# A change to a kernel

A Trainium2 kernel in raw Bass. Each change is traced through the code before it is run; then its result is given, and at the end why.

## The inputs

From the reference program:

~~~python
D_MODEL = 1024
BATCH = 1
SEQ = 512
DEPTH = 2
GRID_W = 64
CTX_LEN = 256
EPS = 1e-6
POOL_WINDOWS = (2, 4, 8, 16)
POOL_GROUPS = len(POOL_WINDOWS)
POOL_GROUP_DIM = D_MODEL // 8
POOL_WIDTH = POOL_GROUPS * POOL_GROUP_DIM
SGU_HEADS = 4
SGU_HEAD_DIM = D_MODEL // 8
SGU_WIDTH = SGU_HEADS * SGU_HEAD_DIM
CHUNK = 128
AB_IN = 2 * POOL_WIDTH + 3 * SGU_WIDTH
AB_MIX = POOL_WIDTH + SGU_WIDTH
FNET_HEADS = 4
FNET_HEAD_DIM = D_MODEL // 8
FNET_WIDTH = FNET_HEADS * FNET_HEAD_DIM
MLA_HEADS = 8
QK_NOPE = 64
QK_ROPE = 32
V_DIM = 64
Q_LORA = D_MODEL // 4
KV_LORA = D_MODEL // 8
MLA_WIDTH = MLA_HEADS * V_DIM
CD_IN = 2 * FNET_WIDTH + Q_LORA + KV_LORA + QK_ROPE + MLA_WIDTH
CD_MIX = FNET_WIDTH + MLA_WIDTH
ROPE_AXIS = QK_ROPE // 2
ROPE_BASE = 10000.0
Q_BLOCK = 128
ALPHA = (2 * DEPTH) ** 0.25
BETA = (8 * DEPTH) ** -0.25
N_EVEN = (DEPTH + 1) // 2
N_ODD = DEPTH // 2
CHUNK_2 = 64
HEAD_DIM = 64
N_HEADS_TOTAL = D_MODEL // HEAD_DIM
N_HEADS_B = N_HEADS_TOTAL // 4
def setup_inputs(seed=0):
    out = dict(first_inputs(seed))
    for name, value in second_inputs(seed + 1).items():
        if name != "x":
            out[name + "_2"] = value
    return out
def setup_inputs(seed=0):
    import zlib
    import numpy as np
    out = dict(_drawn_inputs(seed))
    spreads = {}
    factors = {'ctx': 8.0,
     'c_ctx': 5.279,
     'ab_b_mod': 8.0,
     'ab_pool_scale': 8.0,
     'ab_sgu_b': 8.0,
     'cd_b_mod': 8.0,
     'cd_q_norm': 8.0,
     'cd_kv_norm': 8.0,
     'cd_w_q_up': 6.632,
     'diff_lambda_k1_2': 8.0,
     'rel_bias_2': 2.681}
    for name, (base, spread) in spreads.items():
        noise = np.random.default_rng([zlib.crc32(name.encode()), seed]).standard_normal(out[name].shape)
        drawn = base * np.exp(spread * noise) if base else spread * noise
        out[name] = __import__('jax').numpy.asarray(drawn.astype(out[name].dtype))
    for name, factor in factors.items():
        out[name] = (out[name] * factor).astype(out[name].dtype)
    return out
~~~

## The kernel

This version passes the check below. Parts that the changes do not touch are left out, as marked.

~~~python
from contextlib import ExitStack
import math
import numpy as np
import concourse.bass as bass
from concourse import mybir
F32 = mybir.dt.float32
F32R = mybir.dt.float32r
ACT = mybir.ActivationFunctionType
ALU = mybir.AluOpType
AX = mybir.AxisListType
P = 128
D = 1024
KT = D // P
L = 512
LC = 256
LA = L + LC
NT = L // P
NC = LC // P
# ... lines 19 to 23 left out
HALO = 8
# ... lines 25 to 29 left out
NEG = -1e30
CAP = 44.0
CW = 256
RANGES = ((0, L), (L, LC))
HALVES = ((0, L // 2), (L // 2, L // 2))
PAD_OFF = (HALO, 2 * HALO + L)
# ... lines 36 to 42 left out
LATENTS, LATENT_Q, LATENT_N = 1024, 256, 416
# ... lines 44 to 49 left out
LATE_MOD = [("ab_w_mod", c0) for c0 in range(2 * D, 3 * D, CW)] + [("cd_w_mod", c0) for c0 in range(0, 3 * D, CW)]
TAIL = 4
FAST_FROM = 2
FAST_ORDER = ((1, "A11", "a"), (6, "S2", "b"), (5, "S1", "c"), (7, "S3", "b"), (2, "A12", "a"), (3, "S4", "c"), (4, "A22", "b"))
FAST_PLACE = {"A11": 0, "A12": 1, "A22": 2, "S1": 3, "S2": 4, "S3": 5, "S4": 6}
STARTS = {0: 0, 1: 512, 3: 896, 2: 1024}
ROWS = {t: STARTS[NT - 1 - t] for t in range(NT)}
# ... lines 57 to 70 stand in the diff
    else:
        AB_STEPS.append(("split", (2, 3, 4, 5, 8, 9)[_i]))
# ... lines 73 to 80 stand in the diff
AB_MID = [(kind, g, r) for kind in ("pool", "sgu") for r in range(2) for g in range(4)]
AB_TAIL = [("norm", "ab_x", 0), ("norm", "ab_x", 1), ("turn", "ab_x", 0), ("norm", "ab_x", 2), ("turn", "ab_x", 1), ("norm", "ab_x", 3),
           ("turn", "ab_x", 2), ("turn", "ab_x", 3), ("norm", "ab_c", 0), ("norm", "ab_c", 1)]
class Signal:
    def __init__(self, sem, step=1):
        self.sem, self.step, self.count, self.values = sem, step, 0, {}
    def mark(self, event):
        self.count += self.step
        self.values[event] = self.count
        return self.sem, self.step
    def __getitem__(self, event):
        return self.sem, self.values.get(event, 1)
    def top(self):
        return self.sem, max(1, self.count, *self.values.values(), 1)
# ... lines 95 to 99 left out
class Ring:
    def __init__(self, slots):
        self.slots, self.at = list(slots), 0
    def take(self):
        self.at += 1
        return self.slots[(self.at - 1) % len(self.slots)]
    def take_pair(self):
        if self.at % 2:
            self.take()
        b = self.take()
        self.take()
        return b
# ... lines 112 to 116 left out
    for ch in (6, 0, 7, 1, 2, 3, 4, 5, 8, 9):
# ... lines 118 to 120 left out
    for ch, columns in enumerate(CD_CHUNKS):
# ... lines 122 to 142 left out
def mix_streams():
# ... lines 144 to 149 left out
    for letter, both in (("a", "band_pair"), ("d", "diff_quad")):
        single = streams[letter]
        streams[letter] = [step for i in range(0, len(single), 2) for step in [(both, *single[i][1:]), *single[i:i + 2]]]
    for letter, both, items in (("c", "band_value_pair", bands), ("g", "diff_value_pair", diffs)):
# ... lines 154 to 171 left out
    for letter, name, n in (("m", "assemble_norm", NT), ("l", "assemble_gain", NT), ("y", "out_end", NT), ("q", "square", NT - 1), ("r", "turn", NT - 1)):
# ... lines 173 to 193 left out
    at = {letter: iter([step for step in steps if engine in MIX_ENGINES[step[0]].split()]) for letter, steps in mix_streams().items()}
    order = [next(at[letter]) for letter in MIX_LETTERS[engine]]
    assert all(next(rest, None) is None for rest in at.values())
# ... lines 197 to 202 left out
def build(nc, A, out):
    ctx = ExitStack()
    names = [0]
    def sb(scope, name, shape, dt=F32):
        names[0] += 1
        return scope.enter_context(nc.sbuf_tensor(f"{name}_{names[0]}", shape, dt))
    with ctx:
        signals = []
        def signal(name, step=1):
            signals.append(Signal(ctx.enter_context(nc.semaphore(name)), step))
# ... lines 213 to 218 stand in the diff
        pool_w_landed, sgu_w_landed, sgu_b_landed = (signal(f"{n}_landed", 16) for n in ("pool_w", "sgu_w", "sgu_b"))
        pre_g_landed = signal("pre_g_landed", 16)
        count_landed, post_g_landed = signal("inv_count_landed", 16), signal("post_g_landed", 16)
        g_row_landed, b_row_landed = signal("g_row_landed", 16), signal("b_row_landed", 16)
# ... lines 223 to 226 left out
        psum_full = signal("psum_full")
        w_hi_made, silu_c_made, mod_row_made = signal("w_hi_made"), signal("silu_c_made"), signal("mod_row_made")
        scaled_act, h_hi_made, ab_kept = signal("scaled_by_act"), signal("h_hi_made"), signal("ab_kept")
# ... lines 230 to 240 left out
        scale_made, part_made, h_lo_made = signal("one_plus_scale_made"), signal("scaled_by_dve"), signal("h_lo_made")
# ... lines 242 to 254 left out
        bank_of, freed = {}, {}
        psum = ctx.enter_context(nc.psum_tensor("psum", [P, 8 * BANK], F32))
        def bank(b, n=BANK, off=0):
            return psum[:, b * BANK + off:b * BANK + off + n]
        def full(event, n=BANK, off=0):
            return bank(bank_of.get(event, 0), n, off)
        def rows(event, p0, p1, n=BANK, off=0):
# ... lines 262 to 276 left out
        main_hi = sb(ctx, "h_hi", [P, KT, L], F32R)
        main_lo = sb(ctx, "h_lo", [P, KT, L], F32R)
# ... lines 279 to 288 left out
        ctx_hi, ctx_lo = sb(ctx_parts, "ctx_hi", [P, KT, LC], F32R), sb(ctx_parts, "ctx_lo", [P, KT, LC], F32R)
# ... lines 290 to 299 left out
        mod_ab = sb(first, "mod", [P, 24, 2])
        mod_cd = sb(first, "mod_odd", [P, 24, 2])
        scale1 = sb(first, "one_plus_scale", [P, KT, 2])
# ... lines 303 to 305 left out
        ctx_scope, ab = ExitStack(), ExitStack()
        CTX = sb(ctx_scope, "CTX", [P, NC, D])
        x_turned = X[:, :, :].rearrange("p q (j n) -> p (q j) n", j=2)
        ctx_turned = CTX[:, :, :].rearrange("p q (j n) -> p (q j) n", j=4)
# ... lines 310 to 312 left out
        pooled_in = sb(ab, "pool_in", [P, 4, HALO * 3 + LA])
# ... lines 314 to 324 left out
        late_w = [t[:, 0:3, :].rearrange("p a b -> p (a b)")[:, 0:KT * CW].rearrange("p (k n) -> p k n", n=CW) for t in (u_gated, silu_ga)]
# ... lines 326 to 395 left out
        turned = {"a": [work[0], work[1]], "b": [work[2], pre_g[:, L:D]]}
# ... lines 397 to 409 left out
        values = {0: ((v_a, 0, 0, 256),), 1: ((v_a, 256, 0, P), (v_c, 0, P, P)), 2: ((v_c, P, 0, 256),), 3: ((v_b, 0, 0, 256),)}
# ... lines 411 to 414 left out
        def tokens(h, k, off, n):
            return h[0][:, k, off:off + n] if off < L else h[1][:, k, off - L:off - L + n]
        h_hi, h_lo = (main_hi, ctx_hi), (main_lo, ctx_lo)
# ... lines 418 to 456 left out
        def weights(key):
            nk, n = shape_of(CHUNK[key])
            return [t[:, 0:nk * n].rearrange("p (k n) -> p k n", k=nk) for t in split_tiles(key)]
# ... lines 460 to 480 left out
        def rows_of(hd):
            return slice(32 * ROPE_AT[hd % 4], 32 * ROPE_AT[hd % 4] + 32)
        def v_place(ch, t):
            return CW * (t % 2) if ch == 6 else 0
        def mod_turn_of(n):
# ... lines 486 to 492 stand in the diff
        work_order += [("ct", c, h) for c in range(NC) for h in range(2)]
        work_order += [("latents", t) for t in range(6)]
        work_order += [("rope", "kr"), ("rope", 0), ("rope", 1)] + [("fnet", g) for g in range(4)]
        work_order += [("attn", t) for t in range(NT)] + [("lnw", "cd", t, h) for t in range(NT) for h in range(2)]
        work_number = {event: i for i, event in enumerate(work_order)}
        def work_tile(event):
            return work[work_number[event] % 3]
        def work_free(event):
            i = work_number[event] - 3
            if i < 0:
                return consts_set["half"]
            was = work_order[i]
            if was[0] == "gb":
                return u_gated_made[was]
            if was[0] == "lnw":
                return residual[was]
            if was[0] == "latents":
                return psum_full["kvt", was[1]]
            if was[0] == "rope":
                return rope_step[was]
            return h_lo_made[was]
# ... lines 514 to 518 left out
        def sync_program(sp):
            loaded = [0]
            def raws_to(end):
                while loaded[0] < min(end + 1, len(PLAN)):
# ... lines 523 to 525 left out
                    if kind == "rows":
                        src = A[name][layer][c0:c0 + 2 * P, :]
                    elif kind == "latents":
                        src = A[name][layer][c0:c0 + L, LATENTS:LATENTS + LATENT_N]
                    elif kind == "pieces":
                        src = A[name][layer][:, c0[-1][0]:c0[-1][0] + c0[-1][1]]
                    elif name == "ab_w_in":
                        src = None
                    else:
                        src = A[name][layer][:, c0:c0 + n]
# ... lines 536 to 546 left out
                    src = A["l_ab_w_in"][c0 // CW].rearrange("p (k n) -> p k n", k=KT) if src is None else src.rearrange("(k p) n -> p k n", p=P)
                    sp.dma_start(dst, src).then_inc(*raw_landed[c % 2].mark(c))
                    loaded[0] += 1
            def mod_chunk(w, c0):
                return A["l_" + w][c0 // CW].rearrange("p (k n) -> p k n", k=KT)
            sp.dma_start(cols[:, :], A["l_columns"]).then_inc(*cols_landed.mark("all"))
            sp.dma_start(ident[:, :], A["k_ident"]).then_inc(*ident_landed.mark("all"))
            for p in range(4):
                for n in (p, p + 4):
                    sp.dma_start(mod_w[n][:, :, :], mod_chunk("ab_w_mod", n * CW)).then_inc(*mod_landed[n].mark(n))
# ... lines 557 to 570 stand in the diff
                before = m - 1 if m > 12 else m - 3
                sp.wait_ge(*psum_full["modp", 8 + before if m > 2 else 7])
                w, c0 = LATE_MOD[m]
                sp.dma_start(late_w[s], mod_chunk(w, c0)).then_inc(*late_landed[s].mark(m))
# ... lines 575 to 606 left out
            sp.wait_ge(*h_lo_made["sgu", 3, 1])
            sp.dma_start(ab_g[:, :], A["ab_ln_g"][0].partition_broadcast(P)).then_inc(*g_row_landed.mark("ab"))
            sp.dma_start(ab_b[:, :], A["ab_ln_b"][0].partition_broadcast(P)).then_inc(*b_row_landed.mark("ab"))
# ... lines 610 to 631 left out
            sp.wait_ge(*h_lo_made["attn", NT - 1])
# ... lines 633 to 646 left out
            for layer in range(DEPTH):
                for s in (("ffn", 1, layer), ("mix", layer), ("ffn", 2, layer)):
# ... lines 649 to 653 left out
                    if s[0] == "mix":
# ... lines 655 to 666 left out
                        sp.wait_ge(*weighed["sum", s, 4 * NT - 1])
# ... lines 668 to 677 left out
        def tensor_program(pe):
            holder = {}
            rot = Ring(range(8))
            def claim(b, event):
                if b in holder:
                    pe.wait_ge(*freed.get(holder[b], (psum_full.sem, 1)))
                holder[b] = event
                bank_of[event] = b
                return b
            def done(m, event):
                m.then_inc(*psum_full.mark(event))
            def mm(o, lhsT, rhs, start, stop):
                return pe.matmul(o, lhsT, rhs, start=start, stop=stop, skip_group_check=True)
            def mm3(o, st_hi, st_lo, mv_hi, mv_lo, start, stop):
                mm(o, st_hi, mv_hi, start, False)
                mm(o, st_hi, mv_lo, False, False)
                return mm(o, st_lo, mv_hi, False, stop)
# ... lines 695 to 697 left out
            def end(key):
                psum_full.values["used", key] = psum_full.count
# ... lines 700 to 711 left out
            def mod_product(n, w, b=None):
                event = ("modp", n)
                b = claim(rot.take() if b is None else b, event)
                for k in range(KT):
                    p0 = 32 * (k % 4)
                    m = mm(psum[p0:p0 + 32, b * BANK:b * BANK + CW], silu_c[:, k, :], w[:, k, :], k < 4, k > KT - 5)
                done(m, event)
            def mod_turn(n, b=None):
                event = ("modt", n)
                b = claim(rot.take() if b is None else b, event)
                pe.wait_ge(*mod_row_made[n])
                for j in range(2):
                    m = pe.transpose(bank(b, P, P * j), mod_row[mod_turn_of(n) % 2][:, j * P:(j + 1) * P], ident[:, :])
                done(m, event)
            def turn(kind, t, src, banks=None):
                for h in range(2):
                    b = claim(banks[h] if banks else rot.take(), (kind, t, h))
                    for k in range(4):
                        m = pe.transpose(bank(b, P, k * P), src[:, (4 * h + k) * P:(4 * h + k + 1) * P], ident[:, :])
                    done(m, (kind, t, h))
            def gate_row(event, mod, h, s):
                b = claim(rot.take(), event)
                pe.wait_ge(*mod_made[11 if mod is mod_ab else 23])
# ... lines 735 to 791 left out
            def keep_busy(n):
                for _ in range(n):
                    mm(bank(7, P), ones[:, :], ones[:, :], True, True)
            def first_mods(p):
# ... lines 796 to 800 left out
                for n in (p, p + 4):
                    mod_turn(n, 4 + n // 4)
            def values_part(p):
                if p < 2:
                    pe.wait_ge(*w_lo_made[("ab_in", 6), "first"] if p == 0 else w_lo_made["ab_in", 6])
                w = weights(("ab_in", 6))
                for k in (2 * p, 2 * p + 1):
                    pe.wait_ge(*h_lo_made["xs", p, k % 2])
                    for t in range(NT):
                        if k == t % 2 == 0:
                            claim(t // 2, ("v", 6, t + 1))
# ... lines 812 to 817 stand in the diff
                w = weights(("ab_in", 0))
                for j in range(2):
                    event = ("ab", 0, j, 0)
                    if p == 0:
                        claim(2 + j, event)
                    for k in (2 * p, 2 * p + 1):
                        m = mm3(full(event), w[0][:, k, j * P:(j + 1) * P], w[1][:, k, j * P:(j + 1) * P], main_hi[:, k, :], main_lo[:, k, :],
                                k == 0, k == KT - 1)
                    if p == 3:
                        done(m, event)
            pe.wait_ge(*ident_landed["all"])
# ... lines 829 to 885 stand in the diff
                    end(("ab_in", step[1]))
                    if step[1] == 7:
                        ring = rot
            mid = Ring([4, 5, 6, 7])
            def pool_group(g, r):
                off, n = RANGES[r]
                b = claim(mid.take(), ("pool", g, r))
                done(mm(bank(b, n), pool_w[:, g, :], pooled_in[:, g, PAD_OFF[r]:PAD_OFF[r] + n], True, True), ("pool", g, r))
# ... lines 894 to 899 left out
            def ab_ready(k):
                pe.wait_ge(*h_lo_made[("pool", k, 0) if k < 4 else ("sgu", k - 4, 0)])
# ... lines 902 to 951 left out
            pe.wait_ge(*h_lo_made["sgu", 3, 1])
# ... lines 953 to 988 left out
            pe.wait_ge(*h_lo_made["xo", NT - 1, 1])
            for ch in range(8):
                w = begin(("cd_in", ch))
                if ch == 4:
                    pe.wait_ge(*h_lo_made["ct", NC - 1, 1])
# ... lines 994 to 1195 left out
            def mixing(layer, before):
# ... lines 1197 to 1218 left out
                for step in MIX_ORDER["pe"]:
# ... lines 1220 to 1304 left out
                    elif kind == "stick_turn":
# ... lines 1306 to 1308 left out
                        pe.wait_ge(*stick_step["weights", s, h])
# ... lines 1310 to 1313 left out
                    elif kind == "stick_value_pair":
# ... lines 1315 to 1317 left out
                        pe.wait_ge(*stick_step["turned", s, h, 2])
                        pe.wait_ge(*stick_step["turned", s, h + 1, 2])
# ... lines 1320 to 1361 left out
        def scalar_program(act):
            def spare_free(key):
                s = key[0]
                if s == "ab_out":
                    act.wait_ge(*h_lo_made["pool", 3, 1])
# ... lines 1367 to 1369 left out
                elif s[0] == "mix":
                    act.wait_ge(*h_lo_made["stick", s, 2])
                else:
                    act.wait_ge(*psum_full["chunk", s, 2 * (slot_of[key] - 2) + 1])
            def split_hi(key):
# ... lines 1375 to 1381 left out
                act.activation(split_tiles(key)[0][:, 0:nk * n], raw[c % 2][:, 0:nk * n], ACT.Copy).then_inc(*w_hi_made.mark(key))
# ... lines 1383 to 1385 left out
            def split_first(key, rest):
                c, at = CHUNK[key], slice(2 * CW, KT * CW) if rest else slice(0, 2 * CW)
                act.wait_ge(*raw_landed[c % 2][c])
                act.activation(split_tiles(key)[0][:, at], raw[c % 2][:, at], ACT.Copy).then_inc(*w_hi_made.mark(key if rest else (key, "first")))
            def split_piece(c, i):
# ... lines 1391 to 1395 left out
                act.activation(split_tiles(key)[0][:, at], raw[CHUNK[key] % 2][:, at], ACT.Copy).then_inc(*w_hi_made.mark((key, i)))
            def copy(o, event, src, kept, name=None, func=ACT.Copy, **kw):
                act.wait_ge(*psum_full[event])
                act.activation(o, src, func, **kw).then_inc(*kept.mark(name or event))
                freed[event] = kept[name or event]
# ... lines 1401 to 1405 left out
            def mod_copy(n):
                i = mod_turn_of(n)
                if i > 1:
                    act.wait_ge(*psum_full["modt", i - 2 if i > 9 else MOD_FIRST[i - 2]])
                event = ("modp", n)
                copy(mod_row[i % 2][:, :], event, full(event, CW), mod_row_made, n)
            def turn(kind, t, hi, off, scale, shift):
# ... lines 1413 to 1426 stand in the diff
                wv = work_tile(event)[:, :].rearrange("p (k n) -> p k n", k=4)
                act.wait_ge(*part_made["sum", event])
                act.activation(tokens(hi, slice(4, 8), off, P), wv, ACT.Copy).then_inc(*h_hi_made.mark(event))
            def split_hi_of(event, o, src, ready):
                act.wait_ge(*ready)
                act.activation(o, src, ACT.Copy).then_inc(*h_hi_made.mark(event))
            def gate_copy(event, s, h):
                copy(gate_rows[:, s, h * BANK:(h + 1) * BANK], event, full(event), gate_row_made)
            def normalize(s, t, tile):
                act.wait_ge(*residual["ln_bias", s, t])
                i = {"ab_x": 0, "ab_c": 4, "cd": 6}[s] + t
                act.activation(tile, tile, ACT.Identity, scale=stat("ln", i, 14, 15), bias=stat("ln", i, 15, 16)).then_inc(*normed.mark((s, t)))
            def turn_square(s, t):
# ... lines 1440 to 1442 left out
                act.activation(wide[1][:, :], X[:, t, :], ACT.Square, scale=D ** -0.5,
                               accum_out=stat("turn", t, 0, 1)).then_inc(*squared.mark(("turn", s, t)))
            def turn_hi(s, t):
                for h in range(2):
                    event = ("rt", s, t, h)
                    act.wait_ge(*psum_full[event])
                    act.activation(main_hi[:, 4 * h:4 * h + 4, t * P:(t + 1) * P], full(event).rearrange("p (k n) -> p k n", k=4),
                                   ACT.Copy).then_inc(*h_hi_made.mark(event))
# ... lines 1451 to 1493 left out
            def features(p):
                event, k = ("xs", p, 0), 2 * p
                w = work_tile(event)
                act.wait_ge(*work_free(event))
                act.wait_ge(*scale_made["ab", p])
                act.wait_ge(*x_landed[p]["turned"])
                act.activation(w[:, :], x_turned[:, k, :], ACT.Identity, scale=scale1[:, k, 0:1], bias=mod_ab[:, k, 0:1]).then_inc(*scaled_act.mark(event))
                act.wait_ge(*scaled_act[event])
                act.activation(main_hi[:, k, :], w[:, :], ACT.Copy).then_inc(*h_hi_made.mark(event))
# ... lines 1503 to 1508 stand in the diff
                if p == 0:
                    split_first(("ab_in", 6), False)
                features(p)
                if p == 0:
# ... lines 1513 to 1531 stand in the diff
                    _, ch, j, r = step
                    off, n = RANGES[r]
                    g, event = 2 * (ch % 2) + j, ("ab", ch, j, r)
# ... lines 1535 to 1541 stand in the diff
                        copy(u_gated[:, g, off:off + n], event, full(event, n), ab_kept)
                    else:
                        act.wait_ge(*work_free(("gb", ch, j, r)))
                        copy(work_tile(("gb", ch, j, r))[:, 0:n], event, full(event, n), gb_silu, func=ACT.Silu)
            for event in AB_MID:
# ... lines 1547 to 1550 left out
                split_hi_of(event, tokens(h_hi, g + 4 * (kind == "sgu"), off, n), work_tile(event)[:, 0:n], part_made[event])
# ... lines 1552 to 1564 left out
            for ch in range(8):
# ... lines 1566 to 1569 left out
                if ch == 5:
                    for t in range(6):
                        w = work_tile(("latents", t))
                        act.wait_ge(*work_free(("latents", t)))
# ... lines 1574 to 1603 left out
            for hd in range(4):
# ... lines 1605 to 1608 left out
                if hd == 1:
                    act.wait_ge(*rope_step["rope", "kr"])
                    for i in range(4):
                        at = rows_of(i)
                        act.activation(kT[i][at, :], krT[at, :], ACT.Copy).then_inc(*keys_shared.mark(i))
# ... lines 1614 to 1682 left out
            def ffn(f, layer, before, more):
# ... lines 1684 to 1694 left out
                def hi_blocks(key, name):
                    if name == "A1":
# ... lines 1697 to 1699 left out
                        src = raw[CHUNK[key] % 2][:, :].rearrange("p (k n) -> p k n", k=KT)[:, :, 0:P]
                    else:
                        dst, src = fast_weights(key, "A22")[0], fast_block(key, 1, 1)
                    act.activation(dst, src, ACT.Copy).then_inc(*w_hi_made.mark((key, name)))
                def hi_mixed(key, name):
                    act.wait_ge(*(fast_first if name in ("S1", "S2") else fast_mixed)[key, name])
                    dst, _, src = fast_weights(key, name)
# ... lines 1707 to 1764 left out
            def mixing(layer, before):
                s = ("mix", layer)
                def put(c0, half_, off, n):
                    dst, scale = feature[c0]
# ... lines 1769 to 1777 left out
                for step in MIX_ORDER["act"]:
# ... lines 1779 to 1805 left out
                    elif kind == "diff_scores":
                        _, i, h, t = step
                        for mp in range(2):
                            w = (map1 if mp else map0)[i % 2][:, 0:(t + 1) * P]
                            act.wait_ge(*maxed["b", s, i, mp])
                            act.activation(w, w, ACT.Exp, bias=stat("diff", i, mp, mp + 1), scale=-1.0, accum_out=stat("diff", i, 2 + mp, 3 + mp)).then_inc(
# ... lines 1812 to 1818 left out
                    elif kind == "stick_log":
# ... lines 1820 to 1826 left out
                        act.activation(soft[:, :], soft[:, :], ACT.Ln, bias=1.0).then_inc(*stick_step.mark(("log", s, h)))
                    elif kind == "stick_exp":
# ... lines 1829 to 1831 left out
                        act.activation(z[:, :], z[:, :], ACT.Exp).then_inc(*stick_step.mark(("weights", s, h)))
# ... lines 1833 to 1841 left out
                    elif kind == "stick_split":
                        i = step[1]
                        act.wait_ge(*stick_step["values", s, 2 * i])
                        act.wait_ge(*stick_step["values", s, 2 * i + 1])
                        if i == 0:
                            act.wait_ge(*psum_full["used", ("mix_in", layer, len(MIX_CHUNKS) - 1)])
                        act.activation(main_hi[:, 5 + i, :], q_c[:, i, :], ACT.Copy).then_inc(*h_hi_made.mark(("stick", s, i)))
# ... lines 1849 to 1874 left out
        def vector_program(dve):
# ... lines 1876 to 1903 left out
            def split_lo_of(event, o, src, hi):
                dve.wait_ge(*h_hi_made[event])
                dve.tensor_tensor(o, src, hi.bitcast(F32), ALU.subtract).then_inc(*h_lo_made.mark(event))
            def bias_variance(event, a, scale, weight=1.0):
                dve.tensor_scalar(a, a, scale / weight ** 2, EPS / weight ** 2, ALU.mult, ALU.add).then_inc(*biased.mark(event))
            dve.memset(silu_c[:, :, :], 0.0).then_inc(*silu_zeroed.mark("all"))
            def mod_turn(n):
                dst, name, ch = mods(n)
                event = ("modt", n)
                if n == 0:
                    dve.wait_ge(*cols_landed["all"])
                dve.wait_ge(*psum_full[event])
                out_ = dst[:, 2 * ch:2 * ch + 2, :]
                for j in range(2):
                    m = dve.tensor_reduce(dst[:, 2 * ch + j, :], full(event, P, P * j).rearrange("p (g c) -> p c g", g=4)[:, 0:2, :], AX.X, ALU.add)
                m.then_inc(*mod_made.mark(("sum", n)))
                freed[event] = mod_made["sum", n]
                dve.wait_ge(*mod_made["sum", n])
                dve.tensor_tensor(out_, out_, col(name, 2 * ch, 2).unsqueeze(2).broadcast_to([P, 2, 2]), ALU.add).then_inc(*mod_made.mark(n))
            def turn(kind, t, hi, lo, off, scale, shift):
# ... lines 1924 to 1936 stand in the diff
                    ks = slice(4 * h, 4 * h + 4)
                    split_lo_of(event, tokens(lo, ks, off, P), work_tile(event)[:, :].rearrange("p (k n) -> p k n", k=4), tokens(hi, ks, off, P))
            def layer_norm(s, t, tile, grow, g_row):
                event, y = ("y", s, t), psum[:, y_bank(s, t) * BANK:(y_bank(s, t) + 2) * BANK]
                if s == "cd":
                    dve.wait_ge(*ln_made["ab_x", t])
                else:
                    dve.wait_ge(*(x_landed[t] if s == "ab_x" else ctx_landed)["all"])
# ... lines 1945 to 1950 left out
                for h in range(2):
                    w, sl = work_tile(("lnw", s, t, h)), slice(h * BANK, (h + 1) * BANK)
                    dve.wait_ge(*work_free(("lnw", s, t, h)))
# ... lines 1954 to 1984 left out
            def turn_scale(s, t):
                if t == 0:
                    dve.wait_ge(*pre_g_landed[s])
                dve.wait_ge(*rsqrt_made["turn", s, t])
                dve.scalar_tensor_tensor(out=wide[1][:, :], in0=X[:, t, :], scalar=stat("turn", t, 2, 3), in1=pre_g[:, :], op0=ALU.mult,
                                         op1=ALU.mult).then_inc(*residual.mark(("scaled", s, t)))
# ... lines 1991 to 2049 left out
            def features(p):
# ... lines 2051 to 2053 left out
                dve.tensor_scalar(scale1[:, 2 * p:2 * p + 2, :], mod_ab[:, 8 + 2 * p:10 + 2 * p, :], 1.0, None, ALU.add).then_inc(*scale_made.mark(("ab", p)))
                event, k = ("xs", p, 1), 2 * p + 1
                w = work_tile(event)
                dve.wait_ge(*work_free(event))
                dve.wait_ge(*x_landed[p]["turned"])
                dve.wait_ge(*scale_made["ab", p])
                dve.tensor_scalar(w[:, :], x_turned[:, k, :], scale1[:, k, 0:1], mod_ab[:, k, 0:1], ALU.mult, ALU.add).then_inc(*part_made.mark(("sum", event)))
                if p == 0:
                    split_first(("ab_in", 6), False)
                dve.wait_ge(*part_made["sum", event])
                for j in range(2):
                    split_lo_of(("xs", p, j), main_lo[:, 2 * p + j, :], work_tile(("xs", p, j))[:, :], main_hi[:, 2 * p + j, :])
                if p == 0:
# ... lines 2067 to 2075 stand in the diff
                dve.wait_ge(*psum_full["v", 7, t])
                for i, ps in zip(heads, places):
                    m = dve.bn_stats(stat("v", i, 0, 6), ps)
                m.then_inc(*v_stats.mark((t, 0)))
                dve.wait_ge(*v_stats[t, 0])
                for i in heads:
                    m = dve.bn_aggr(stat("v", i, 6, 8), stat("v", i, 0, 6))
                m.then_inc(*v_stats.mark((t, 1)))
                dve.wait_ge(*v_stats[t, 1])
                bias_variance(("v", t), v_stat(t, 7), 1.0)
                dve.wait_ge(*rsqrt_made["v", t])
                for hd, i, ps in zip(range(4), heads, places):
# ... lines 2088 to 2114 stand in the diff
                        dve.tensor_tensor(u_gated[:, g, off:off + n], u_gated[:, g, off:off + n], work_tile(event)[:, 0:n],
                                          ALU.mult).then_inc(*u_gated_made.mark(event))
            def mid_product(event):
                kind, g, r = event
                off, n = RANGES[r]
                w = work_tile(event)[:, 0:n]
                dve.wait_ge(*work_free(event))
                dve.wait_ge(*psum_full[event])
                if kind == "pool":
                    dve.scalar_tensor_tensor(out=w, in0=full(event, n), scalar=col("ab_pool_scale", g), in1=silu_ga[:, g, off:off + n],
                                             op0=ALU.mult, op1=ALU.mult).then_inc(*part_made.mark(event))
                    freed[event] = part_made[event]
                    return
                dve.tensor_tensor(w.rearrange("p (q i) -> p q i", i=P), full(event, n).rearrange("p (q i) -> p q i", i=P),
                                  sgu_b[:, g, :].unsqueeze(1).broadcast_to([P, n // P, P]), ALU.add).then_inc(*part_made.mark(("biased", event)))
                freed[event] = part_made["biased", event]
                dve.wait_ge(*part_made["biased", event])
                dve.tensor_tensor(w, w, u_gated[:, g, off:off + n], ALU.mult).then_inc(*part_made.mark(event))
# ... lines 2133 to 2198 left out
            def fold_tokens(hd):
                near, away = f_in[:, hd, 0:2 * P], f_in[:, hd, 2 * P:]
                dve.wait_ge(*cd_kept["cd", hd // 2, hd % 2])
                dve.tensor_tensor(f_fh[:, hd, :], near, away, ALU.subtract)
                dve.tensor_tensor(near, near, away, ALU.add).then_inc(*f_folded.mark(("near", hd)))
                dve.wait_ge(*f_folded["near", hd])
                dve.tensor_tensor(away[:, 0:P], near[:, 0:P], near[:, P:], ALU.add)
                dve.tensor_tensor(away[:, P:], near[:, 0:P], near[:, P:], ALU.subtract).then_inc(*f_folded.mark(hd))
            def x_rows(t):
                if t == 0:
                    dve.wait_ge(*g_row_landed["ab"])
                    dve.wait_ge(*b_row_landed["ab"])
# ... lines 2211 to 2349 left out
            def ffn(f, layer, before, more):
# ... lines 2351 to 2377 left out
                def lo_blocks(key, name):
                    dve.wait_ge(*w_hi_made[key, name])
                    if name == "A1":
                        dst, hi = [w_split[slot_of[key]][j][:, 0:2 * L].rearrange("p (k n) -> p k n", k=KT) for j in (1, 0)]
                        src = raw[CHUNK[key] % 2][:, :].rearrange("p (k n) -> p k n", k=KT)[:, :, 0:P]
                    else:
                        hi, dst, _ = fast_weights(key, "A22")
                        src = fast_block(key, 1, 1)
# ... lines 2386 to 2440 left out
                        dve.tensor_tensor(rest, rest, wide[q % 2][:, quarter:], ALU.mult).then_inc(*fast_summed.mark((s, q, "end")))
# ... lines 2442 to 2484 left out
            def mixing(layer, before):
# ... lines 2486 to 2500 left out
                for step in MIX_ORDER["dve"]:
# ... lines 2502 to 2510 left out
                    elif kind == "band_scores":
                        _, i, h, t = step
                        width, near = (t + 1) * P, min((t + 1) * P, 256)
# ... lines 2514 to 2528 left out
                        dve.tensor_tensor_reduce(out=w[:, width - near:width], in0=full(event, near, width - near), in1=band_bias[:, h, 256 - near:256],
                                                 scale=1.0, scalar=lowest if width > near else -NEG, op0=ALU.add, op1=ALU.min,
# ... lines 2531 to 2635 left out
                        dve.tensor_tensor(ov, ov, sub_g[:, :].unsqueeze(1).broadcast_to([P, 4, 64]), ALU.mult).then_inc(*ob_step.mark(("done", s, t)))
# ... lines 2637 to 2652 left out
        def gpsimd_program(pool):
# ... lines 2654 to 2663 left out
            for g, window in enumerate(POOL_WINDOWS):
# ... lines 2665 to 2668 left out
                src, width, span, side = pooled_in[:, g, :], LA + 3 * HALO, 1, 0
                while span < window:
                    width -= span
                    dst = sums[:, side, :]
                    pool.tensor_tensor(dst[:, 0:width], src[:, 0:width], src[:, span:span + width], ALU.add).then_inc(*pooled.mark(("sum", g, span)))
                    pool.wait_ge(*pooled["sum", g, span])
                    src, side, span = dst, 1 - side, 2 * span
# ... lines 2676 to 2730 left out
                        pool.tensor_scalar(band_bias[:, :, :], band_bias[:, :, :], -1.0, 0.0, ALU.mult, ALU.add).then_inc(*masked.mark((s, "bias")))
# ... lines 2732 to 2795 left out
def kernel(**inputs):
# ... lines 2797 to 2812 left out
    A = {n: nc.dram_tensor(f"in_{n}", a.shape, mybir.dt.from_np(a.dtype), kind="ExternalInput").ap()
# ... lines 2814 to 2818 left out
~~~

## The check

Each version is built for the chip and then run in the instruction-level simulator with its race detector on. The run must end, and the outputs must be finite and agree with the reference within bounds. A version can fail by a data race, a semaphore race, a deadlock, NaN or inf, wrong values, a read of memory that it has not written, or a refusal by the build. The simulator fills memory that was never written with NaN and refuses most reads of bytes that still belong to an earlier tile. The race detector takes semaphore waits and drains, with what follows from them, as order. Queue order serves between TensorE's matmuls and transposes, except in the row-tile case below; on another engine it does not order a compute instruction's write after an earlier compute instruction's read, whatever the distance. It also counts as data races, when nothing orders them, two engines on one PSUM bank and 32-partition quadrant, reads included; two matmuls from different row tiles of one tiling mode into one bank and quadrant; and two Pool instructions in which different Q7 cores both read or both write the same 16 partitions, the cores being counted from each operand's start partition. A wait on an engine's compute instruction covers its earlier compute instructions. Most reads of SBUF or PSUM bytes last written under another tensor's name are refused, padding included.

## Change 1, to the kernel above

~~~diff
--- before.py
+++ after.py
@@ -57,14 +57,11 @@
 SW = 1280
 LAST = ("ffn", 2, DEPTH - 1)
 MOD_FIRST = (0, 4, 1, 5, 2, 6, 3, 7)
-AB_STEPS = [("turn", 5), ("made", 0, 0, 0), ("made", 0, 1, 0), ("v", 6, 4), ("v", 6, 5), ("end", 6), ("split", 7),
-            ("group", 0, 0, 1), ("group", 0, 1, 1), ("end", 0), ("split", 1), ("mod", 8, 9)]
+AB_STEPS = [("split", 7), ("made", 0, 0, 0), ("made", 0, 1, 0), ("made", 0, 0, 1), ("made", 0, 1, 1), ("mod", 8), ("end", 0), ("split", 1)]
 for _t in range(6):
-    AB_STEPS += [("v", 7, _t), ("vn", _t)]
-    if _t % 2:
-        AB_STEPS.append(("mod", 9 + _t, 10 + _t))
+    AB_STEPS += [("v", 7, _t), ("vn", _t), ("mod", 9 + _t)]
 AB_STEPS.append(("end", 7))
-MOD_BEHIND = {(1, 0, 0): (16, 17), (1, 1, 0): (18, 19), (2, 0, 0): (20,), (2, 1, 0): (21,), (3, 0, 0): (22,), (3, 1, 0): (23,)}
+MOD_BEHIND = {(1, 0, 0): (15, 16), (1, 0, 1): (17,), (1, 1, 0): (18, 19), (2, 0, 0): (20,), (2, 1, 0): (21,), (3, 0, 0): (22,), (3, 1, 0): (23,)}
 for _i, _ch in enumerate((1, 2, 3, 4, 5, 8, 9)):
     if _ch == 9:
         AB_STEPS.append(("split_out",))
@@ -73,8 +70,7 @@
     for _j in range(2):
         for _r in range(2):
             AB_STEPS.append(("group", _ch, _j, _r))
-            if (_ch, _j, _r) in MOD_BEHIND:
-                AB_STEPS.append(("mod", *MOD_BEHIND[_ch, _j, _r]))
+            AB_STEPS += [("mod", n) for n in MOD_BEHIND.get((_ch, _j, _r), ())]
             if _ch in (4, 5) and _r == 0:
                 AB_STEPS.append(("gate", _ch - 4, _j))
     AB_STEPS.append(("end", _ch))
@@ -213,6 +209,7 @@
             return signals[-1]
         cols_landed, ident_landed = signal("columns_landed", 16), signal("ident_landed", 16)
         x_landed, ctx_landed = [signal(f"x_landed_{i}", 16) for i in range(NT)], signal("ctx_landed", 16)
+        ctx_part_landed = [signal(f"ctx_part_landed_{i}", 16) for i in range(4)]
         raw_landed = [signal(f"raw_landed_{i}", 16) for i in range(2)]
         mod_landed = [signal(f"mod_w_landed_{i}", 16) for i in range(8)]
         late_landed = [signal(f"late_mod_landed_{i}", 16) for i in range(3)]
@@ -486,7 +483,7 @@
             return MOD_FIRST.index(n) if n < 8 else n
         def mods(n):
             return (mod_ab, "ab_b_mod", n) if n < 12 else (mod_cd, "cd_b_mod", n - 12)
-        work_order = [("xs", p, j) for p in range(4) for j in range(2)] + [("xt", t, h) for t in range(NT, NT + NC) for h in range(2)]
+        work_order = [event for p in range(4) for event in (("xs", p, 0), ("xs", p, 1), ("xc", p))]
         work_order += [("gb", ch, j, r) for ch in (8, 9) for j in range(2) for r in range(2)] + AB_MID
         for step, *which in AB_TAIL:
             work_order += [(("lnw", *which) if step == "norm" else ("xo", which[1])) + (h,) for h in range(2)]
@@ -557,14 +554,15 @@
                 sp.dma_start(X[:, p, :], A["l_x_turned"][p]).then_inc(*x_landed[p].mark("turned"))
                 if p == 0:
                     raws_to(1)
-            sp.dma_start(CTX[:, :, :], A["l_ctx_turned"]).then_inc(*ctx_landed.mark("turned"))
+                at = slice(2 * p * LC, (2 * p + 2) * LC)
+                sp.dma_start(CTX[:, :, :].rearrange("p q n -> p (q n)")[:, at], A["l_ctx_turned"].rearrange("p q n -> p (q n)")[:, at]).then_inc(
+                    *ctx_part_landed[p].mark(p))
             def plain_tokens():
                 sp.wait_ge(*scaled_act["xs", 3, 0])
                 sp.wait_ge(*part_made["sum", ("xs", 3, 1)])
                 for t in range(NT):
                     sp.dma_start(X[:, t, :], A["x"][0, t * P:(t + 1) * P, :]).then_inc(*x_landed[t].mark("all"))
-                sp.wait_ge(*scaled_act["xt", NT + 1, 0])
-                sp.wait_ge(*part_made["sum", ("xt", NT + 1, 1)])
+                sp.wait_ge(*scaled_act["xc", 3])
                 sp.dma_start(CTX[:, :, :], A["ctx"][0].rearrange("(t p) d -> p t d", p=P)).then_inc(*ctx_landed.mark("all"))
             def late(m):
                 s = m % 3 if m < 12 else 0
@@ -812,6 +810,31 @@
                             bank_of["v", 6, t] = t // 2
                         mm3(full(("v", 6, t), CW, v_place(6, t)), tokens(h_hi, k, t * P, P), tokens(h_lo, k, t * P, P), w[0][:, k, :],
                             w[1][:, k, :], k == t % 2 == 0, k == KT - 1)
+            def ctx_values_part(p):
+                w = weights(("ab_in", 6))
+                pe.wait_ge(*h_lo_made["xc", p])
+                if p == 0:
+                    claim(6, ("v", 6, 5))
+                    bank_of["v", 6, 4] = 6
+                for k in (2 * p, 2 * p + 1):
+                    for t in (4, 5):
+                        m = mm3(full(("v", 6, t), CW, v_place(6, t)), tokens(h_hi, k, t * P, P), tokens(h_lo, k, t * P, P), w[0][:, k, :],
+                                w[1][:, k, :], k == t % 2 == 0, k == KT - 1)
+                if p == 3:
+                    done(m, ("v", 6, 5))
+                    end(("ab_in", 6))
+            def ctx_group_part(p):
+                w = weights(("ab_in", 0))
+                if p == 0:
+                    claim(7, ("ab", 0, 1, 1))
+                    bank_of["ab", 0, 0, 1] = 7
+                for j in range(2):
+                    event = ("ab", 0, j, 1)
+                    for k in (2 * p, 2 * p + 1):
+                        m = mm3(full(event, LC, j * LC), w[0][:, k, j * P:(j + 1) * P], w[1][:, k, j * P:(j + 1) * P], ctx_hi[:, k, :], ctx_lo[:, k, :],
+                                k == j == 0, k == KT - 1)
+                    if p == 3:
+                        done(m, event)
             def group_part(p):
                 if p < 2:
                     pe.wait_ge(*w_lo_made[("ab_in", 0), "first"] if p == 0 else w_lo_made["ab_in", 0])
@@ -829,57 +852,55 @@
             pe.wait_ge(*silu_c_made["c_ctx"])
             pe.wait_ge(*consts_set["ones"])
             keep_busy(15)
+            def pair_parts(p):
+                values_part(p)
+                if p < 3:
+                    group_part(p)
+                ctx_values_part(p)
+                if p == 3:
+                    group_part(p)
+                ctx_group_part(p)
             first_mods(0)
             keep_busy(12)
-            values_part(0)
-            group_part(0)
+            pair_parts(0)
             first_mods(1)
-            keep_busy(6)
             first_mods(2)
-            values_part(1)
-            group_part(1)
+            pair_parts(1)
             first_mods(3)
-            values_part(2)
-            group_part(2)
-            values_part(3)
-            group_part(3)
+            pair_parts(2)
+            pair_parts(3)
             rot.at = 0
-            near = Ring((6, 7, 4, 2, 3))
+            near = Ring((5, 4, 2, 3, 7))
             open_turn = []
-            def close_turns(ring):
-                while open_turn:
-                    mod_turn(open_turn.pop(0), ring.take())
-            def late_products(numbers, ring):
-                for n in numbers:
-                    m = n - 8
-                    s = m % 3 if m < 12 else 0
-                    pe.wait_ge(*late_landed[s][m])
-                    mod_product(n, late_w[s], ring.take())
-                close_turns(ring)
-                open_turn.extend(numbers)
+            def close_turn(ring):
+                if open_turn:
+                    mod_turn(open_turn.pop(), ring.take())
+            def late_product(n, w, ring):
+                mod_product(n, w, ring.take())
+                close_turn(ring)
+                open_turn.append(n)
             ring = near
             for step in AB_STEPS:
                 kind = step[0]
                 if kind == "v":
                     _, ch, t = step
                     w = begin(("ab_in", ch)) if t == 0 else weights(("ab_in", ch))
-                    if ch == 6:
-                        pe.wait_ge(*h_lo_made["xt", t, 1])
-                    if t % 2 == 0 or ch == 7:
-                        b = claim(5 if ch == 6 else near.take(), ("v", ch, t + 1 if ch == 6 else t))
-                    bank_of["v", ch, t] = b
+                    b = claim(near.take(), ("v", ch, t))
                     for k in range(KT):
                         m = mm3(bank(b, CW, v_place(ch, t)), tokens(h_hi, k, t * P, P), tokens(h_lo, k, t * P, P), w[0][:, k, :], w[1][:, k, :],
                                 k == 0 and v_place(ch, t) == 0, k == KT - 1)
                     done(m, ("v", ch, t))
                 elif kind == "mod":
-                    late_products(step[1:], ring)
+                    m = step[1] - 8
+                    s = m % 3 if m < 12 else 0
+                    pe.wait_ge(*late_landed[s][m])
+                    late_product(8 + m, late_w[s], ring)
                 elif kind == "group":
                     _, ch, j, r = step
                     w = begin(("ab_in", ch)) if j == r == 0 else weights(("ab_in", ch))
                     project(("ab", ch, j, r), w, j * P, P, h_hi, h_lo, *RANGES[r], ring)
                     if (ch, j, r) == (3, 1, 1):
-                        close_turns(rot)
+                        close_turn(rot)
                 elif kind == "gate":
                     gate_row(step, mod_ab, step[2], step[1])
                 elif kind == "end":
@@ -1413,14 +1434,13 @@
                 event = (kind, t, 0)
                 wv = work_tile(event)[:, :].rearrange("p (k n) -> p k n", k=4)
                 act.wait_ge(*work_free(event))
-                act.wait_ge(*(ctx_landed["turned"] if kind == "xt" else psum_full[event]))
-                src = ctx_turned[:, 0:4, (t - NT) * P:(t - NT + 1) * P] if kind == "xt" else full(event).rearrange("p (k n) -> p k n", k=4)
+                act.wait_ge(*psum_full[event])
+                src = full(event).rearrange("p (k n) -> p k n", k=4)
                 for k in range(4):
                     m = act.activation(wv[:, k, :], src[:, k, :], ACT.Identity, scale=scale[:, k:k + 1], bias=shift[:, k:k + 1])
                     if k == 3:
                         m.then_inc(*scaled_act.mark(event))
-                if kind != "xt":
-                    freed[event] = scaled_act[event]
+                freed[event] = scaled_act[event]
                 act.wait_ge(*scaled_act[event])
                 act.activation(tokens(hi, slice(0, 4), off, P), wv, ACT.Copy).then_inc(*h_hi_made.mark(event))
                 event = (kind, t, 1)
@@ -1503,6 +1523,17 @@
                 event = ("xs", p, 1)
                 act.wait_ge(*part_made["sum", event])
                 act.activation(main_hi[:, k + 1, :], work_tile(event)[:, :], ACT.Copy).then_inc(*h_hi_made.mark(event))
+            def ctx_features(p):
+                event = ("xc", p)
+                w = work_tile(event)[:, :].rearrange("p (k n) -> p k n", k=2)
+                act.wait_ge(*work_free(event))
+                act.wait_ge(*ctx_part_landed[p][p])
+                for i in range(2):
+                    k = 2 * p + i
+                    m = act.activation(w[:, i, :], ctx_turned[:, k, :], ACT.Identity, scale=scale1[:, k, 1:2], bias=mod_ab[:, k, 1:2])
+                m.then_inc(*scaled_act.mark(event))
+                act.wait_ge(*scaled_act[event])
+                act.activation(ctx_hi[:, 2 * p:2 * p + 2, :], w, ACT.Copy).then_inc(*h_hi_made.mark(event))
             for p in range(4):
                 mod_copy(p)
                 mod_copy(p + 4)
@@ -1513,19 +1544,15 @@
                     split_first(("ab_in", 0), False)
                     split_first(("ab_in", 6), True)
                     split_first(("ab_in", 0), True)
-            turn("xt", 4, h_hi, L, scale1[:, :, 1], mod_ab[:, 0:8, 1])
+                ctx_features(p)
             for step in AB_STEPS:
                 kind = step[0]
-                if kind == "turn":
-                    t = step[1]
-                    turn("xt", t, h_hi, t * P, scale1[:, :, 1], mod_ab[:, 0:8, 1])
-                elif kind == "split":
+                if kind == "split":
                     split_at(CHUNK["ab_in", step[1]])
                 elif kind == "split_out":
                     split_at(CHUNK["ab_out", 0])
                 elif kind == "mod":
-                    for n in step[1:]:
-                        mod_copy(n)
+                    mod_copy(step[1])
                 elif kind == "gate":
                     gate_copy(step, step[1], step[2])
                 elif kind in ("group", "made"):
@@ -1535,7 +1562,7 @@
                     if ch < 2:
                         if ch == j == r == 0:
                             act.wait_ge(*zeroed["all"])
-                        copy(pooled_in[:, g, PAD_OFF[r]:PAD_OFF[r] + n], event, full(event, n), ab_kept)
+                        copy(pooled_in[:, g, PAD_OFF[r]:PAD_OFF[r] + n], event, full(event, n, j * LC if ch == 0 and r else 0), ab_kept)
                     elif ch < 4:
                         copy(silu_ga[:, g, off:off + n], event, full(event, n), ab_kept, func=ACT.Silu)
                     elif ch < 6:
@@ -1924,13 +1951,12 @@
                 event = (kind, t, 1)
                 wv = work_tile(event)[:, :].rearrange("p (k n) -> p k n", k=4)
                 dve.wait_ge(*work_free(event))
-                dve.wait_ge(*(ctx_landed["turned"] if kind == "xt" else psum_full[event]))
-                src = ctx_turned[:, 4:8, (t - NT) * P:(t - NT + 1) * P] if kind == "xt" else full(event).rearrange("p (k n) -> p k n", k=4)
+                dve.wait_ge(*psum_full[event])
+                src = full(event).rearrange("p (k n) -> p k n", k=4)
                 for k in range(4):
                     m = dve.tensor_scalar(wv[:, k, :], src[:, k, :], scale[:, 4 + k:5 + k], shift[:, 4 + k:5 + k], ALU.mult, ALU.add)
                 m.then_inc(*part_made.mark(("sum", event)))
-                if kind != "xt":
-                    freed[event] = part_made["sum", event]
+                freed[event] = part_made["sum", event]
                 dve.wait_ge(*part_made["sum", event])
                 for h in range(2):
                     event = (kind, t, h)
@@ -2067,9 +2093,10 @@
                     split_first(("ab_in", 0), False)
                     split_first(("ab_in", 6), True)
                     split_first(("ab_in", 0), True)
+                event = ("xc", p)
+                split_lo_of(event, ctx_lo[:, 2 * p:2 * p + 2, :], work_tile(event)[:, :].rearrange("p (k n) -> p k n", k=2), ctx_hi[:, 2 * p:2 * p + 2, :])
             for p in range(4):
                 features(p)
-            turn("xt", 4, h_hi, h_lo, L, scale1[:, :, 1], mod_ab[:, 0:8, 1])
             def v_norms(t):
                 heads = [4 * t + hd for hd in range(4)]
                 places = [full(("v", 6 + hd // 2, t), P, hd % 2 * P + v_place(6 + hd // 2, t)) for hd in range(4)]
@@ -2088,27 +2115,24 @@
                     m = dve.tensor_scalar(v_norm[:, t, hd * P:(hd + 1) * P], ps, stat("v", i, 6, 7), stat("v", i, 8, 9), ALU.subtract, ALU.mult)
                 m.then_inc(*v_normed.mark(t))
                 freed["v", 6, t] = freed["v", 7, t] = v_normed[t]
-            last_mods = []
+            last_mod = [None]
             for step in AB_STEPS:
                 kind = step[0]
-                if kind == "turn":
-                    t = step[1]
-                    turn("xt", t, h_hi, h_lo, L + (t - NT) * P, scale1[:, :, 1], mod_ab[:, 0:8, 1])
-                elif kind == "vn":
+                if kind == "vn":
                     v_norms(step[1])
                 elif kind == "split":
                     split_at(CHUNK["ab_in", step[1]])
                 elif kind == "split_out":
                     split_at(CHUNK["ab_out", 0])
                 elif kind == "mod":
-                    for n in last_mods:
-                        mod_turn(n)
-                    last_mods[:] = step[1:]
+                    if last_mod[0]:
+                        mod_turn(last_mod[0])
+                    last_mod[0] = step[1]
                 elif kind == "group":
                     _, ch, j, r = step
                     off, n = RANGES[r]
                     if (ch, j, r) == (3, 1, 1):
-                        mod_turn(last_mods[0])
+                        mod_turn(last_mod[0])
                     if ch > 7:
                         event, g = ("gb", ch, j, r), 2 * (ch % 2) + j
                         dve.wait_ge(*gb_silu["ab", ch, j, r])
~~~

### Trace

1. Hunks in order.
   - AB_STEPS and MOD_BEHIND: the context turn and v-6 steps go, `made` steps for (0, j, 1) come in, and mods become single.
   - Signals: four `ctx_part_landed`.
   - Work order: `("xc", p)` after each xs pair, in `work[3]`.
   - SP: CTX arrives in four parts, and the plain reload waits only on `scaled_act["xc", 3]`.
   - PE: `ctx_values_part` uses bank 6 and `ctx_group_part` uses bank 7. `pair_parts` is new, `keep_busy(6)` goes, and `near` becomes (5, 4, 2, 3, 7).
   - ACT: `ctx_features`, the turn without its xt branch, single mods, and the copy of (0, j, 1) at column offset `j * LC`.
   - DVE: the ctx low part is made in `features`, and `last_mod` holds one number.

2. Work tiles. The order runs xs00→0, xs01→1, xc0→2, xs10→0, and so on up to xc3→2 (index 11). `work_free(("xs", 1, 0))` looks at index 0 and returns `h_lo_made["xs", 0, 0]`. For xc1 (index 5) it returns `h_lo_made["xc", 0]`. The low part is the tile's last reader and comes after `h_hi_made`, so both readers are covered. For xc0, i-3 = -1 and the wait is `consts_set["half"]`. The first gb event, index 12, reuses tile 0 after `h_lo_made["xs", 3, 0]`. This is sound.

3. CTX bytes. The `ctx_turned` view has (q j) = 8 rows of 256. Part p copies flat columns 512p to 512p+511, which are rows 2p and 2p+1. `ctx_features(p)` reads k = 2p and 2p+1 after `ctx_part_landed[p][p]`. Each part has its own semaphore, so no completions mix. The plain reload waits on `scaled_act["xc", 3]`. ACT is the only reader of the turned data, and that wait covers its earlier reads. `scale1[:, k, 1:2]` is ready because ACT's `features(p)` waited on `scale_made["ab", p]`.

4. Flags in bank 6. For p = 0, k = 0, t = 4 the start is `k == t % 2 == 0`, true, which clears the bank. For t = 5 it is false at column offset 256, and its bits are clear, so it overwrites. The Trainium skill's page on PSUM states that rule. Later k values accumulate. Only `("v", 6, 5)` is marked, after both halves at k = 7. The readers are the v norms for t = 4 and 5, which wait on `psum_full["v", 7, t]`, issued later still. Bank 6 is not in `near`. This closes.

5. Flags in bank 7. At p = 0, j = 0, k = 0 `k == j == 0` is true and clears the bank, then k = 1 adds. For j = 1, k = 0 the start is false, so columns 256..511 are overwritten, and k = 1 adds. At p = 1 and 2 both halves add. The values come out right.

6. When may bank 7 be read? At p = 3 the PE order is: j = 0 with k = 6 and 7 (six matmuls into columns 0..255), `done(m, ("ab", 0, 0, 1))`, then j = 1 with k = 6 and 7 (six matmuls into columns 256..511 of the same bank), then `done(m, ("ab", 0, 1, 1))`. If the first increment brings `psum_full` to N, the second brings it to N+1, and the six j = 1 matmuls lie between.
   ACT takes `("made", 0, 0, 1)` through `copy(...)`, whose only wait for PSUM is `act.wait_ge(*psum_full[event])`, value N. It then reads `full(event, n, 0)`, bank 7 columns 0..255, on all 128 partitions.

7. Does another wait put the j = 1 matmuls before that read? ACT's earlier steps are `ctx_features(3)`, the split of 7, `made` (0,0,0) and `made` (0,1,0).
   - The two copies wait for counts marked by `group_part(3)`, which is issued before `ctx_group_part(3)`.
   - If the split waits on the use of chunk 6, that count is taken by `end(("ab_in", 6))` in `ctx_values_part(3)`, earlier still. The lines of that wait are left out.
   - Chunk 0's end is recorded only after the bank-7 groups, and its splitting successor follows the `made` steps on ACT.

   So no wait seen reaches N+1.

8. The reverse order: does PE wait on ACT between the two `done` calls? `ctx_group_part` claims only at p = 0, and the loop over j has no wait. Neither side is ordered. Disjoint columns do not help: the skill's PSUM section gives the collision per bank × quadrant, whichever columns are touched, with a TensorE write against a ScalarE read included. The two accesses share bank 7 and all four quadrants. This is a bank conflict on the printed lines.

9. Other shared banks. The main chunk-0 groups sit in banks 2 and 3 alone. `keep_busy` writes bank 7 only before the first claim of bank 7, since `keep_busy(6)` is gone. The product banks and any filler inside `first_mods` are left out, so nothing is concluded there.

10. `near` by hand: product 8→5, v7,0→4, product 9→2, turn 8→3, v7,1→7, product 10→5, turn 9→4, v7,2→2, product 11→3, turn 10→7. Turn 9 in bank 4 waits for `v_normed[0]`, and DVE does vn 0 before it needs turn 9. Turn 10 waits for `v_normed[1]`, and DVE runs vn 1 before `mod 10`. v7,1 claims bank 7 after ACT's copy of (0, 1, 1). There is no cycle.

11. Mods. DVE at `mod 9` sums turn 8, which PE issues after product 9. ACT's copy of 10 waits for turn 8, already issued then. `last_mod` at (3, 1, 1) is 23, and PE closes the same turn there. The numbers run 8, 9..14, 15, 16, 17..23 with none missing.

12. Start of the pairs. `pair_parts(0)` waits on `h_lo_made["xc", 0]`. ACT reaches it after features and splits, DVE after its own, and neither needs a PE result from inside the pair. No deadlock shows.

13. Weighing: data movement, flags, rings and tile reuse hold. The fault is ACT's copy of `("ab", 0, 0, 1)` from bank 7, released while PE still has six matmuls for `("ab", 0, 1, 1)` to write there. It is unordered in the program whatever the timing, so the detector should report it before any output is compared. The forecast is a data race by PSUM bank conflict.

Verdict before the run: it fails with a data race (chance of passing: 7 in 100).

### Result

The version failed with a data race.

~~~text
PsumBankConflict: PSUM bank conflict (core 0): Activation READ(psum) and the earlier PE WRITE(psum) both use PSUM bank 7, partitions 0-31, and nothing orders them: the earlier instruction is PE instruction #351 and engine Activation is only synchronized with PE instructions through #345.
Prior Instruction I-1009 :  PE Matmult out=[dt.float32@psum_set+3840:[[4096, 128], [1, 256]]] in=[dt.float32r@ctx_hi_29_set+1792:[[2048, 128], [1, 256]], dt.float32r@w_lo_10_set+1920:[[2048, 128], [1, 128]]] start_tensor_calc=False stop_tensor_calc=True tile_size=(128, 128) tile_position=(0, 0)  update:S[psum_full]++1
Current Instruction I-18945 : ACT Activation wait:S[psum_full]>=20 out=[dt.float32@pool_in_59_set+528:[[3168, 128], [1, 256]]] in=[dt.float32@psum_set+3584:[[4096, 128], [1, 256]], 0, 1, 0] func=ActivationFunctionType.Copy  update:S[ab_kept]++1
~~~

## Trying a fix

Steps 6 to 8 found this fault. The Activation wait `psum_full` >= 20 is the mark of `("ab", 0, 0, 1)`; it covers PE through #345. PE #351 is the sixth, last j = 1 matmul, writing bank 7 at offset 3840 while Activation reads from 3584. Both bank-7 events need one mark, set after both halves. Bank 6 already has that.

~~~diff
--- before.py
+++ after.py
@@ -834,6 +834,7 @@
                         m = mm3(full(event, LC, j * LC), w[0][:, k, j * P:(j + 1) * P], w[1][:, k, j * P:(j + 1) * P], ctx_hi[:, k, :], ctx_lo[:, k, :],
                                 k == j == 0, k == KT - 1)
-                    if p == 3:
-                        done(m, event)
+                if p == 3:
+                    done(m, event)
+                    psum_full.values["ab", 0, 0, 1] = psum_full.count
             def group_part(p):
                 if p < 2:
~~~

The last j = 1 matmul now carries count 20 for both events, so either copy waits for all bank-7 writes. PE waits on nothing between the halves, so no cycle arises. `v7,1` still claims bank 7 after the copy of `("ab", 0, 1, 1)`, which follows the other copy on ACT. Later counts fall by one, but are looked up by name. The left-out banks in `first_mods` could still hide wrong values; passing is likelier than not. Chance of passing: 83 in 100.

The patched version passed the check.

The run confirms that one mark after the last j = 1 matmul closes the race and that no second fault shows in the check; the patched version was not run on a chip. The patch cures the fault. It gives up only the overlap of ACT's first context copy with the j = 1 matmuls, and that overlap was the conflict. The forecast's doubt about the left-out banks in `first_mods` did not come true.

## Why change 1 failed

The rule is that accesses by two engines to one PSUM bank and 32-partition quadrant need an order, reads included, even at disjoint columns. The check states it, and the Trainium skill's PSUM page supports it.

Before the change the two context groups were `group` steps, each handed the bank ring through `project`, so each likely had a bank and a mark of its own; the lines of `project` are left out.

The fault could give wrong values on a chip: that page records a TensorE write against a ScalarE read raising `PSUM_COLLISION`, and colliding readers mostly getting wrong data. This kernel on a chip: not run.

The trace in hindsight. The trace's forecast of a PSUM bank conflict was right, and steps 6 to 8 decided it. Step 1 is false where it puts `("xc", p)` "in `work[3]`": the tile is `work[work_number[event] % 3]`, and indices 2, 5, 8 and 11 all give `work[2]`, as step 2 has it for index 11. Step 7 rested partly on the left-out wait of the split, and the message settles that doubt. Step 9 left `first_mods` open; the patched version keeps it unchanged and passes.

To carry over. When a change packs two accumulation groups into one PSUM bank and quadrant, check that another engine's read of the first group is ordered against every matmul of the second, whether the read or the matmul comes first, since disjoint columns of one bank and quadrant still collide.
